# A change to a kernel

A Trainium2 kernel in raw Bass. Each change is traced through the code before it is run; then its result is given, and at the end why.

## The inputs

From the reference program:

~~~python
D_MODEL = 1024
BATCH = 1
SEQ = 512
DEPTH = 2
GRID_W = 64
CTX_LEN = 256
N_EVEN = (DEPTH + 1) // 2
N_ODD = DEPTH // 2
EPS = 1e-6
ROPE_THETA = 10000.0
CONV_K = 5
Q_BLOCK = 128
DN_HEADS = 8
DN_DK = 128
DN_DV = 128
DN_CHUNK = 64
SSD_HEADS = 16
SSD_HEAD_DIM = 64
SSD_GROUPS = 2
SSD_STATE = 128
SSD_CHUNK = 128
SSD_INNER = SSD_HEADS * SSD_HEAD_DIM
DA_HEADS = 8
DA_DIM = 64
MLA_HEADS = 8
MLA_Q_RANK = 512
MLA_KV_RANK = 256
MLA_NOPE = 128
MLA_ROPE = 64
MLA_V = 128
FFN_HIDDEN = ((8 * D_MODEL + 3 * 256 - 1) // (3 * 256)) * 256
DN_QK = DN_HEADS * DN_DK
DN_VW = DN_HEADS * DN_DV
SSD_BC = SSD_GROUPS * SSD_STATE
EV_CONV = 2 * DN_QK + DN_VW + SSD_INNER + 2 * SSD_BC
EV_GATE = DN_VW + SSD_INNER
EV_SMALL = 4 * DN_HEADS + 2 * SSD_HEADS
EV_IN = EV_CONV + EV_GATE + EV_SMALL
EV_CONV_SPLITS = [DN_QK, 2 * DN_QK, 2 * DN_QK + DN_VW, 2 * DN_QK + DN_VW + SSD_INNER, 2 * DN_QK + DN_VW + SSD_INNER + SSD_BC]
EV_MIX = DN_VW + SSD_INNER
DA_QK = DA_HEADS * 2 * DA_DIM
~~~

The reference program's inputs, by name, type and shape:

~~~text
x: float32 [1, 512, 1024]
c: float32 [1, 1024]
ctx: float32 [1, 256, 1024]
c_ctx: float32 [1024]
ada_w: float32 [2, 1024, 6144]
ada_b: float32 [2, 6144]
norm_mix: float32 [2, 1024]
norm_ffn: float32 [2, 1024]
ffn_w_in: float32 [2, 1024, 5632]
ffn_w_out: float32 [2, 2816, 1024]
ev_w_in: float32 [1, 1024, 6720]
ev_conv_w: float32 [1, 5, 4608]
ev_conv_b: float32 [1, 4608]
dn_a_log: float32 [1, 2, 8]
dn_dt_bias: float32 [1, 2, 8]
dn_norm: float32 [1, 128]
ssd_a_log: float32 [1, 2, 16]
ssd_dt_bias: float32 [1, 2, 16]
ssd_d: float32 [1, 16]
ssd_norm: float32 [1, 1024]
ev_w_out: float32 [1, 2048, 1024]
od_w_in: float32 [1, 1024, 3904]
da_q_norm: float32 [1, 64]
da_k_norm: float32 [1, 64]
da_lambda: float32 [1, 4, 64]
da_sub_norm: float32 [1, 128]
mla_q_a_norm: float32 [1, 512]
mla_w_uq: float32 [1, 512, 1536]
mla_kv_a_norm: float32 [1, 256]
mla_w_ukv: float32 [1, 256, 2048]
mla_q_norm: float32 [1, 192]
mla_k_norm: float32 [1, 192]
od_w_out: float32 [1, 2048, 1024]
~~~

## The kernel

This version passes the check below. Parts that the changes do not touch are left out, as marked.

~~~python
import math
from contextlib import ExitStack
import numpy as np
import concourse.bass as bass
from concourse import mybir
P = 128
D = 1024
KD = D // P
LAT = 512
CTX = 256
T = LAT + CTX
HALF = T // 2
# ... lines 13 to 68 left out
ADA_FIRST = 8
# ... lines 70 to 76 stand in the diff
    out = np.zeros((P, C_ALL), np.float32)
# ... lines 78 to 97 left out
def schedule():
    table, slab, use, chunk = {}, 0, 0, 0
    stages = [("in0", 26, 1), ("out0", 8, 0)]
# ... lines 101 to 107 stand in the diff
        slab += n
# ... lines 109 to 115 stand in the diff
SITEMS = ((0, 4), (0, 5), (1, 4), (1, 5), (0, 0), (0, 3), (0, 1), (0, 2), (1, 0), (1, 3), (1, 1), (1, 2))
SUNITS = {0: (0, 0), 1: (0, 1), 2: (1, 0), 3: (1, 1), 4: (0, 2), 6: (0, 3), 7: (0, 4), 8: (0, 5), 9: (1, 2), 10: (1, 3), 11: (1, 4),
          12: (1, 5)}
SFIN = {2: ((0, 4),), 3: ((0, 5),), 4: ((1, 4),), 5: ((1, 5),), 8: ((0, 1),), 9: ((0, 2),), 10: ((0, 0),), 11: ((0, 3),),
# ... lines 120 to 123 left out
SQUARED0 = {r: sum(len(SQUARED[x]) for x in range(1, r)) for r in (1, 2, 3)}
ADDED = {r: [(k, parts) for k, parts in SQUARED[r] if 0 < k < KD - 1] for r in (1, 2, 3)}
# ... lines 126 to 132 stand in the diff
          "ss_su": ("rec_su", 20), "ss_ssum": ("dn_ss", 2), "sd_turn": ("dn_x6", 12), "sd_bc": ("dn_y5", 12), "sd_tok": ("dn_kv", 24),
# ... lines 134 to 144 left out
def small_vectors(a):
    v = np.zeros((P, SMALL), np.float32)
    def put(col, src):
        src = np.asarray(src).reshape(-1, P)
# ... lines 149 to 163 left out
    for col, src in ((V_DAQ, a["da_q_norm"]), (V_DAK, a["da_k_norm"]),
                     (V_MQR, a["mla_q_norm"][:, P:P + 64]), (V_MKR, a["mla_k_norm"][:, P:P + 64])):
# ... lines 166 to 177 left out
def slabs(a):
    S = schedule()
# ... lines 180 to 190 left out
    cols("out0", by_row(a["ev_w_out"][0]), 8, P)
# ... lines 192 to 199 stand in the diff
    cols("qk1", w1, 8, 256)
# ... lines 201 to 210 left out
    gate = np.zeros((P, KD, P), np.float32)
    gate[:, :, 0:64] = w0[:, :, EV_MAIN:EV_IN]
    return out, gate.reshape(P, KD * P)
def ada_blocks(w):
# ... lines 215 to 219 left out
    rows = np.asarray(w).transpose(0, 2, 1).reshape(48, 2, P, D).transpose(0, 2, 1, 3)
# ... lines 221 to 223 left out
def build(nc, a, out, scr):
    f32, f32r = mybir.dt.float32, mybir.dt.float32r
    ALU, ACT, AX = mybir.AluOpType, mybir.ActivationFunctionType, mybir.AxisListType
    ds = bass.ds
    S = schedule()
    whole = ExitStack()
    table = {}
    def sig(name):
        name = SHARED[name][0] if name in SHARED else name
        if name not in table:
            table[name] = whole.enter_context(nc.semaphore(name))
        return table[name]
    def past(name):
        return SHARED[name][1] if name in SHARED else 0
    def tile(stack, name, shape, dt=f32):
        return stack.enter_context(nc.sbuf_tensor(name, [P] + shape, dt))
    with whole:
# ... lines 241 to 246 left out
        raw = [raws[:, j, :] for j in range(2)]
# ... lines 248 to 253 left out
        gone = tile(whole, "gone", [36 * 48])
# ... lines 255 to 258 left out
        ps = whole.enter_context(nc.psum_tensor("ps", [P, 8, 512], f32))
# ... lines 260 to 268 left out
        def banks(b, n, w):
            return ps[:, b:b + n, :].rearrange("p b n -> p (b n)")[:, 0:w]
        def halved(pair):
            return ps[:, 2 * pair:2 * pair + 2, 0:HALF]
        def in_halves(t):
            return t.rearrange("p (x n) -> p x n", x=2)
# ... lines 275 to 277 left out
        Wh = [tile(gemm, f"Wh{j}", [2048], f32r) for j in range(2)]
        Wl = [tile(gemm, f"Wl{j}", [2048], f32r) for j in range(2)]
        with ExitStack() as st:
            Hh, Hl = tile(st, "Hh", [KD, T], f32r), tile(st, "Hl", [KD, T], f32r)
# ... lines 282 to 298 left out
            with ExitStack() as s2:
# ... lines 300 to 306 stand in the diff
                uh, ul = ([tile(s2, f"{n}{j}", [T], f32r) for j in range(2)] for n in ("uh", "ul"))
                tile(s2, "unused", [1024])
# ... lines 309 to 365 left out
        def place(name, kb, shape, dt=f32):
            with ExitStack() as st:
                if kb:
                    tile(st, f"{name}_at", [256 * kb])
                return tile(st, name, shape, dt)
# ... lines 371 to 380 left out
        cbd = place("cbd", 14, [P + NT * 32])
        cbf, dte = cbd[:, 0:P], cbd[:, P:P + NT * 32].rearrange("p (t n) -> p t n", t=NT)
# ... lines 383 to 388 stand in the diff
        das, dak, mkh, mkl, mqh, mql, mrs = ([place(f"{n}{j}", at + (b0, b1)[j], shape, f32r) for j in range(2)] for n, at, b0, b1, shape in (
# ... lines 390 to 402 left out
        def loop(eng, n, body, first=0):
            if n - 1 > first:
                with eng.Fori(first, n - 1) as i:
                    body(i, False)
            body(n - 1, True)
# ... lines 408 to 414 left out
        def wide(t, k=KD, w=256):
            return t[:, 0:k * w].rearrange("p (k n) -> p k n", k=k)
        def load_slab(sp, n, i):
            w = width(n, i)
            sp.wait_ge(sig("slab_lo"), 2 * i + n + 1)
            for x in range(2):
                h = slice(x * w // 2, (x + 1) * w // 2)
                src = a["slabs"][n + 2 * i, :, h] if type(i) is int else \
                    a["slabs"][ds(2 * i + n, 1), :, h].rearrange("a p n -> p (a n)")
                sp.dma_start(raw[n % 2][:, h], src).then_inc(sig(f"slab_in{n % 2}"), 16)
        def width(n, i):
            n = n + 2 * i if type(i) is int else n
            if n == S["lat1"][0] + 3 or S["uq1"][0] <= n < S["ukv1"][0]:
# ... lines 428 to 434 stand in the diff
            if before is not None:
                act.wait_ge(sig("gemm_done"), before)
            nc.scalar.activation(Wh[n % 2][:, 0:w], raw[n % 2][:, 0:w], ACT.Copy).then_inc(sig("slab_hi"), 1)
        def lo_slab(pool, n, i):
            w = width(n, i)
            pool.wait_ge(sig("slab_hi"), 2 * i + n + 1)
            nc.gpsimd.tensor_tensor(Wl[n % 2][:, 0:w], raw[n % 2][:, 0:w], Wh[n % 2][:, 0:w].bitcast(f32),
                                    ALU.subtract).then_inc(sig("slab_lo"), 1)
# ... lines 443 to 461 left out
        def slab_ready(pe, n, i):
            pe.wait_ge(sig("slab_lo"), 2 * i + n + 3)
        def pe_wide(pe, name, k, hh, hl, w, ready=None, r=None):
# ... lines 465 to 479 left out
            def body(i, last, slabs=(0, 1)):
                for jj in slabs:
# ... lines 482 to 484 left out
                    for cc in range(2):
                        lw, ll = wide(Wh[slot], k), wide(Wl[slot], k)
                        ins = product(pe, cc, 2 * i + u0 + jj,
                                      lambda c: (lw[:, c, cc * P:(cc + 1) * P], ll[:, c, cc * P:(cc + 1) * P]),
                                      lambda c, t0, t1: (hh[:, c, t0:t1], hl[:, c, t0:t1]), k, w,
                                      ready=ready if jj == 0 and cc == 0 else None)
# ... lines 491 to 497 stand in the diff
            if r == 2:
                pe.wait_ge(sig("ada_taken"), ADA_ROWED + 32)
# ... lines 500 to 503 left out
        def pe_out(pe, name, r, tokens, w, order=None, arrived=None):
            n0, ns, u0, c0 = S[name]
            def chunk(k, j, **more):
                lw, ll = wide(Wh[(n0 + k) % 2], 16, P), wide(Wl[(n0 + k) % 2], 16, P)
                def ready(s):
# ... lines 509 to 532 left out
        def first_mixed(pe, k, s0, s1):
            n0, ns, u0, c0 = S["out0"]
# ... lines 535 to 542 left out
            product(pe, k, u0 if s0 == 0 else None, lambda c: (lw[:, c, :], ll[:, c, :]), mixed_tokens, 16, T,
# ... lines 544 to 562 stand in the diff
                chunk(k, k, use=u0 + k // 2)
# ... lines 564 to 571 left out
        def normed(pe, r):
            return lambda s: pe.wait_ge(sig(("lo_even", "lo_odd")[s % 2]), 4 * r + s // 2 + 1)
        def pe_rows(pe, name, k, hh, hl):
            n0, ns, u0, c0 = S[name]
            def body(i, last):
# ... lines 577 to 619 left out
            def step(c):
                normed(pe, 0)(c)
                if c == 0:
                    pe.wait_ge(sig("gate_lo"), 1)
                    slab_ready(pe, 0, 0)
                    for cc in range(2):
                        pe.wait_ge(sig(f"gemm_evac{cc}"), 1)
                for cc, (h, l) in enumerate(((wide(Wh[0]), wide(Wl[0])), (wide(gWh, KD, P), wide(gWl, KD, P)))):
                    wh, wl = h[:, c, 0:P], l[:, c, 0:P]
                    for b, _, t0, t1 in EVEN:
                        o = ps[:, 2 * cc + b, 0:HALF]
                        nc.tensor.matmul(o, wh, Hh[:, c, t0:t1], start=(c == 0), stop=False)
                        nc.tensor.matmul(o, wh, Hl[:, c, t0:t1], start=False, stop=False)
                        ins = nc.tensor.matmul(o, wl, Hh[:, c, t0:t1], start=False, stop=(c == KD - 1))
                    if c == KD - 1:
                        ins.then_inc(sig("gates_done" if cc else "gemm_done"), 1)
# ... lines 636 to 981 left out
        UNITS = []
        for first, n, w, span, gain, r in ((0, 8, LAT, 64, V_DAQ, 0), (8, 8, T, 64, V_DAK, 1), (36, 1, T, 64, V_MKR, 3),
                                           (16, 8, LAT, P, V_MQN, None), (24, 4, LAT, 64, V_MQR, 2), (28, 8, T, P, V_MKN, None)):
# ... lines 985 to 1073 left out
        ITEMS = []
        for hh in range(2):
# ... lines 1076 to 1083 left out
        def pe_attention(pe):
# ... lines 1085 to 1144 left out
            def turn(i, first, last):
                for n in range(12):
                    if not (last and n == 11):
                        scores(i, n + 1)
                    two, one = ((i, n - x) if n >= x else (i - 1, n - x + 12) for x in (2, 1))
# ... lines 1150 to 1164 left out
            turned(3, 11, 0)
# ... lines 1166 to 1180 stand in the diff
                if k >= 2:
# ... lines 1182 to 1204 left out
        def pairbank(pair, w):
            return banks(2 * pair, 2, w)
        def act_sums(act, r, w, wides, ready=None, weights=None):
# ... lines 1208 to 1258 left out
        def act_out(act, name, r):
# ... lines 1260 to 1272 left out
            for k in range(KD):
# ... lines 1274 to 1276 left out
                if k in (1, 4):
                    act.wait_ge(sig(f"gemm_evac{k // 4}"), u0 + 5)
                    act_square(act, r, 8 + k // 4)
            hi_slab(act, n0 + 9, 0, before=c0 + 8)
            act_root(act, r, 1)
# ... lines 1282 to 1288 stand in the diff
            for s in range(3):
                hi_slab(act, n0 + s + 1, 0, before=c0 + 2 * s)
# ... lines 1291 to 1305 left out
        def act_stage(act, name, evac, prefetch=True, begun=False):
            n0, ns, _, c0 = S[name]
            def body(i, last, taken=False):
                for jj in range(2):
                    if not (last and jj == 1 and not prefetch) and not (taken and jj == 0):
                        hi_slab(act, n0 + jj + 1, i, before=4 * i + c0 + 2 * jj)
                    if evac:
# ... lines 1313 to 1319 stand in the diff
                act.wait_ge(sig("gemm_done"), 4 * i + c0 + 2 * jj + cc + 1)
# ... lines 1321 to 1328 left out
                nc.scalar.activation(ybuf[cc][:, 0:770], ubuf[cc][:, 0:770], ACT.Copy, scale=vec[:, ds(V_TAP + m, 1)])\
                    .then_inc(sig("tap0"), 1)
# ... lines 1331 to 1514 left out
        def act_ssd(act):
# ... lines 1516 to 1621 left out
            for c in range(8, 16):
# ... lines 1623 to 1632 stand in the diff
            u, per, half, _ = late_chunk(name, i, jj)
            act.wait_ge(sig("late_c"), past("late_c") + 2)
            for c in range(per):
                j = c if per == 2 else jj
# ... lines 1637 to 1669 stand in the diff
                act.wait_ge(sig("at_m"), past("at_m") + 12 * i + n + 1)
# ... lines 1671 to 1845 left out
                    act.sem_inc(sig("gemm_evac1"), 1)
# ... lines 1847 to 1854 left out
        def pool_stage(pool, name, prefetch=True, first=0):
            n0, ns, _, c0 = S[name]
            def body(i, last):
                for jj in range(2):
                    if not (last and jj == 1 and not prefetch):
                        lo_slab(pool, n0 + jj + 1, i)
            loop(pool, ns // 2, body, first)
# ... lines 1862 to 1953 left out
        def pool_ssd(pool):
# ... lines 1955 to 1993 left out
            for i in range(-1, max(SFIN) + 1):
# ... lines 1995 to 2004 left out
# ... lines 2005 to 2010 stand in the diff
# ... lines 2011 to 2015 left out
            nc.gpsimd.tensor_tensor(gWl[:, :], graw[:, :], gWh[:, :].bitcast(f32), ALU.subtract).then_inc(sig("gate_lo"), 1)
# ... lines 2017 to 2019 left out
            pool.wait_ge(sig("lo_even"), 4)
            pool.wait_ge(sig("lo_odd"), 4)
            for j in range(2):
                for e in (0, 514, 772):
                    nc.gpsimd.memset(ubuf[j][:, e:e + 2], 0.0).then_inc(sig("edges"), 1)
# ... lines 2025 to 2034 left out
# ... lines 2035 to 2043 stand in the diff
            pool.wait_ge(sig("at_pv"), past("at_pv") + 45)
            lo_slab(pool, S["out1"][0], 0)
# ... lines 2046 to 2108 left out
        def dve_ada(dve, u, half, j, x):
# ... lines 2110 to 2115 left out
            if x:
                dve.wait_ge(sig("ada_taken"), 2 * u + ADA_TAKEN + 2)
                nc.vector.tensor_tensor(mod[:, :, ds(u + 16, 1)], macc[:, :, j:j + 1],
                                        vec[:, ds(u + 16, 1)].unsqueeze(1).broadcast_to([P, 2, 1]), ALU.add).then_inc(sig("mod_evac"), 1)
        def dve_late(dve, name, i, jj):
            if name not in LATE:
# ... lines 2122 to 2128 stand in the diff
                dve.wait_ge(sig(f"ada_in{j}"), 8 * ADA_FIRST + 16 * (ADA_IN0 - ADA_FIRST) + 16 * half + 16)
# ... lines 2130 to 2136 stand in the diff
            nc.vector.tensor_tensor(mod[:, 0:two, ds(u + 2 * ADA_IN0, per)], macc[:, 0:two, at],
                                    vec[:, ds(u + 2 * ADA_IN0, per)].unsqueeze(1).broadcast_to([P, two, per]), ALU.add)\
                .then_inc(sig("mod_evac"), 1)
        def dve_mod_first(dve, b):
            dve.wait_ge(sig("ada_sum"), b + 1)
            nc.vector.tensor_tensor(mod[:, :, b:b + 9:8], ps[:, 6 + b % 2, 0:4].rearrange("p (c x) -> p x c", x=2),
                                    vec[:, b:b + 9:8].unsqueeze(1).broadcast_to([P, 2, 2]), ALU.add).then_inc(sig("mod_evac"), 1)
# ... lines 2144 to 2420 left out
                nc.vector.tensor_tensor(Wl[n % 2][:, :], raw[n % 2][:, :], Wh[n % 2][:, :].bitcast(f32), ALU.subtract).then_inc(sig("slab_lo"), 1)
# ... lines 2422 to 2471 left out
        def residual(dve, use, pair, layer, part, k, w, cols=None):
            dve.wait_ge(sig("gemm_done"), use)
            c = 48 * layer + 8 * part
            for b, at, t0, t1 in cols or (((0, 0, 0, HALF), (1, 0, HALF, LAT), (1, LAT - HALF, LAT, T)) if w == T else ((0, 0, 0, w),)):
                x = xT[:, ds(k, 1), t0:t1].rearrange("p a t -> p (a t)")
                mod = modc if t0 >= LAT else modl
                ins = nc.vector.scalar_tensor_tensor(x, ps[:, 2 * pair + b, at:at + t1 - t0], mod[:, ds(k + c, 1)], x, ALU.mult, ALU.add)
            ins.then_inc(sig(f"gemm_evac{pair}"), 1)
# ... lines 2480 to 2496 left out
        def dve_out(dve, name, r, layer, w):
            n0, ns, u0, c0 = S[name]
# ... lines 2499 to 2513 left out
# ... lines 2514 to 2520 stand in the diff
# ... lines 2521 to 2528 left out
            def between(k):
                if k < 2:
                    residual_half(dve, 2, 1, 6 + k, k, 0, 5, c0 + 7 + k)
# ... lines 2532 to 2569 stand in the diff
                w, z, e = chunk_width(x), SQUARES.index(x), STORED.index(x)
# ... lines 2571 to 2691 left out
            dve.sem_inc(sig("gemm_evac0"), 1)
            dve.sem_inc(sig("gemm_evac1"), 1)
# ... lines 2694 to 2751 left out
        def sp_stage(sp, name, start=0):
            n0, ns, _, c0 = S[name]
            with sp.Fori(start, ns // 2) as i:
# ... lines 2755 to 2761 stand in the diff
            if b >= 2:
                sp.wait_ge(sig("ada_rows"), b - 1)
            sp.dma_start(ada[b % 2][:, :], a["ada"][b]).then_inc(sig(f"ada_in{b % 2}"), 16)
        def load_ada_turn(sp, u):
# ... lines 2766 to 2769 left out
            sp.dma_start(ada[u % 2][:, 0:D], a["ada"][ADA_FIRST + u // 2, :, (u % 2) * D:(u % 2) * D + D]).then_inc(sig(f"ada_in{u % 2}"), 16)
# ... lines 2771 to 2773 left out
        def sync_program(sp):
# ... lines 2775 to 2894 left out
            for i in range(1, 4):
                for hh in range(2):
# ... lines 2897 to 2904 left out
                    for x in range(2):
# ... lines 2906 to 2912 stand in the diff
            sp.wait_ge(sig("out_done"), past("out_done") + 16 * KD)
# ... lines 2914 to 2974 left out
def kernel(**inputs):
    import concourse.bacc as bacc
# ... lines 2977 to 2983 stand in the diff
              "xT": np.ascontiguousarray(tokens.T).reshape(KD, P, T), "consts": constants(),
              "cond": np.broadcast_to(np.stack([host["c"][0], host["c_ctx"]]), (P, 2, D))}
# ... lines 2986 to 2998 left out
~~~

## The check

Each version is built for the chip and then run in the instruction-level simulator with its race detector on. The run must end, and the outputs must be finite and agree with the reference within bounds. A version can fail by a data race, a semaphore race, a deadlock, NaN or inf, wrong values, a read of memory that it has not written, or a refusal by the build. The simulator fills memory that was never written with NaN and refuses most reads of bytes that still belong to an earlier tile.

## Change 1, to the kernel above

~~~diff
--- before.py
+++ after.py
@@ -70,7 +70,9 @@
 ADA_IN0 = 24
 ADA_TAKEN = 2 + ADA_FIRST
 ADA_ROWED = ADA_TAKEN + 4 * (ADA_IN0 - ADA_FIRST)
-LATE = {"fi00": (0, 2, 0), "fo00": (12, 1, 6), "fi01": (16, 2, 10), "fo01": (32, 1, 18), "fi02": (36, 2, 22)}
+LATE = {"fi01": (0, 1, 0), "fo01": (4, 1, 4), "fi02": (8, 1, 8), "fo02": (12, 1, 12), "fi03": (16, 2, 16), "fo03": (24, 1, 20),
+        "fi04": (28, 2, 24), "fo04": (36, 1, 28), "fi05": (40, 2, 32)}
+BOTH = ("fi01", "fo01", "fi02", "fo02")
 def constants():
     i = np.arange(P)
     lower, upper = i[:, None] <= i[None, :], i[:, None] >= i[None, :]
@@ -101,7 +103,7 @@
     for layer in (0, 1):
         if layer:
             stages += [("qk1", 8, 1), ("lat1", 4, 1), ("dv1", 4, 1), ("uq1", 6, 1), ("ukv1", 8, 1), ("out1", 8, 0)]
-        for g, n in enumerate(GROUPS):
+        for g, n in enumerate(GROUPS[layer]):
             stages += [(f"fi{layer}{g}", n, 1), (f"fo{layer}{g}", 4, 1)]
     for name, n, wide in stages:
         table[name] = (slab, n, use, chunk)
@@ -109,7 +111,7 @@
         chunk += (2 * n if wide else n) - (name == "lat1")
         use += n if wide else n // 2
     return table
-GROUPS = (8, 8, 6)
+GROUPS = ((2, 4, 4, 4, 4, 4), (8, 8, 6))
 ATT_ORDER = (8, 9, 10, 0, 11, 1, 12, 2, 13, 3, 14, 4, 15, 5, 6, 7)
 ORDER = ((4, 5, 0, 1, 2, 3), (5, 4, 3, 2, 1, 0))
 INTRA = (4, 5, 0, 3, 1, 2)
@@ -126,7 +128,9 @@
 ADDED0 = {r: sum(len(ADDED[x]) for x in range(1, r)) for r in (1, 2, 3)}
 SPLIT0 = {r: sum(KD - WHOLE[x] for x in range(1, r)) for r in (1, 2, 3)}
 NORM_OF = {1: (0, 3, V_NFFN), 2: (1, 0, V_NMIX + 8), 3: (1, 3, V_NFFN + 8)}
-SHARED = {"dn_oq": ("graw_in", 16), "out_done": ("x_in0", 16), "kr_in": ("x_in2", 16), "un_hi": ("rstd_ln", 1), "un_lo": ("rstd_done", 1), "uh0": ("sd_in0", 48), "uh1": ("sd_in1", 48), "dn_z": ("gate_exp", 4), "dn_w": ("edges", 6),
+SHARED = {"st_s": ("sq_done", 8), "st_hi": ("sq_used", 8), "st_lo": ("sq_used2", 8), "st_done": ("hi_done", 8), "st_m1": ("mod_done", 8),
+          "st_u": ("lo_even", 4), "st_v": ("lo_odd", 4), "st_sl": ("mdl_shift", 4), "st_hd": ("tap0", 36), "t_b": ("cum_sums", 1),
+          "t_hi": ("cum_ready", 6), "t_lo": ("ld_dz", 32), "dn_oq": ("graw_in", 16), "out_done": ("x_in0", 16), "kr_in": ("x_in2", 16), "un_hi": ("rstd_ln", 1), "un_lo": ("rstd_done", 1), "uh0": ("sd_in0", 48), "uh1": ("sd_in1", 48), "dn_z": ("gate_exp", 4), "dn_w": ("edges", 6),
           "dn_r6": ("gate_hi", 1), "dn_tx0": ("silu_c", 2), "late_c": ("gate_hi", 3), "dn_yy": ("cum_exp", 3), "dn_tx1": ("gate_rows", 1), "dn_qk": ("gates_done", 1),
           "dn_kc": ("gate_turned", 1), "dn_sv": ("gate_step", 26), "dn_ks": ("gate_lo", 1), "dn_kr": ("lam_step", 1),
           "sd_tr": ("dn_tr", 12), "sd_d": ("dn_d", 12), "sd_y": ("dn_kk", 12), "ss_ch": ("rec_ks", 20),
@@ -192,8 +196,8 @@
     cols("out1", by_row(a["od_w_out"][0]), 8, P)
     for layer in range(2):
         fi, fo = by_row(a["ffn_w_in"][layer]).reshape(P, KD, 2, HIDDEN), by_row(a["ffn_w_out"][layer])
-        for g, n in enumerate(GROUPS):
-            c0 = sum(GROUPS[:g])
+        for g, n in enumerate(GROUPS[layer]):
+            c0 = sum(GROUPS[layer][:g])
             for s in range(n):
                 put(S[f"fi{layer}{g}"][0] + s, fi[:, :, :, P * (c0 + s):P * (c0 + s + 1)])
             cols(f"fo{layer}{g}", fo[:, c0:c0 + n], 4, 256)
@@ -300,7 +304,6 @@
                 Gh, Gl = tile(s2, "Gh", [8, T], f32r), tile(s2, "Gl", [8, T], f32r)
                 sgb = [tile(s2, f"sgb{j}", [T]) for j in range(2)]
                 hdb = [tile(s2, f"hdb{j}", [T]) for j in range(2)]
-                adl = tile(s2, "adl", [2, D])
             with ExitStack() as s2:
                 ebuf = [tile(s2, f"ebuf{j}", [T]) for j in range(4)]
                 usq, urs = ([tile(s2, f"{n}{j}", [T]) for j in range(2)] for n in ("usq", "urs"))
@@ -383,6 +386,13 @@
         grows, heads_of = place("grows", 32, [T], f32r), place("heads_of", 72, [32 * 64], f32r)
         MhL, MhC = place("MhL", 32, [16, LAT], f32r), place("MhC", 80, [16, CTX], f32r)
         MlL, MlC = place("MlL", 64, [8, LAT], f32r), place("MlC", 96, [8, CTX], f32r)
+        G0h, G0l = place("G0h", 80, [4, T], f32r), place("G0l", 92, [4, T], f32r)
+        Tb = [tuple(place(f"T{n}{j}", 104 + 12 * j + 6 * x, [4, HALF], f32r) for x, n in enumerate("hl")) for j in range(3)]
+        sg, hd, adl = place("sg", 140, [T]), place("hd", 143, [T]), place("adl", 146, [2, D])
+        first_sum, gate_sum, up_sum = place("first_sum", 154, [HALF])[:, :], gone[:, 0:HALF], gone[:, HALF:T]
+        junk = place("junk", 140, [D])[:, :]
+        weight_sums = {1: place("sum1", 30, [512])[:, :], 3: place("sum3", 14, [512])[:, :], 6: gone[:, T:T + 512]}
+        spare = [place(f"spare{j}", kb, [2, HALF])[:, :, :] for j, kb in enumerate((86, 89, 98, 101))]
         sx = [xT[:, 4 * g:4 * g + 4, :] for g in range(2)]
         sflat = raws[:, :, :].rearrange("p a n -> p (a n)")
         sB, sC = ([sflat[:, 2048 * x + g * T:2048 * x + (g + 1) * T] for g in range(2)] for x in range(2))
@@ -428,7 +438,11 @@
                 return 1024
             if S["ukv1"][0] <= n < S["out1"][0]:
                 return 512
-            return 256 * GROUPS[2] if any(S[f"fo{l}2"][0] <= n < S[f"fo{l}2"][0] + 4 for l in (0, 1)) else 2048
+            for l in (0, 1):
+                for g, m in enumerate(GROUPS[l]):
+                    if S[f"fo{l}{g}"][0] <= n < S[f"fo{l}{g}"][0] + 4:
+                        return 256 * m
+            return 2048
         def hi_slab(act, n, i, before=None):
             w = width(n, i)
             act.wait_ge(sig(f"slab_in{n % 2}"), 32 * i + 32 * (n // 2 + 1))
@@ -491,7 +505,8 @@
             if r:
                 halves()
                 body(0, False, (1,))
-            loop(pe, ns // 2, body, 1 if r else 0)
+            if ns > 2:
+                loop(pe, ns // 2, body, 1 if r else 0)
         def pe_part_sum(pe, r, x):
             t0, t1 = HALVES[r][x]
             o = ps[:, 6 + x, 0:t1 - t0]
@@ -544,19 +559,19 @@
                     ready=lambda s: pe.wait_ge(sig("mix_lo"), past("mix_lo") + s + 1), cols=BY_STREAM,
                     done="gemm_done" if s1 == 16 else None, span=(s0, s1))
         def pe_fo_split(pe):
-            n0, ns, u0, c0 = S["fo02"]
-            first, n = sum(GROUPS[:2]), GROUPS[2]
+            n0, ns, u0, c0 = S["fo05"]
+            first, n = sum(GROUPS[0][:5]), GROUPS[0][5]
             def chunk(k, j, **more):
                 slot = (n0 + k // 2) % 2
                 lw, ll = wide(Wh[slot], n), wide(Wl[slot], n)
                 def ready(s):
                     if j == 0:
                         pe.wait_ge(sig("hid_lo"), first + s + 1)
-                    if (j, s) == (8, 5):
+                    if (j, s) == (8, n - 1):
                         pe_part_sum(pe, 2, 0)
                 at = (k % 2) * P
                 product(pe, k % 2, lhs=lambda c: (lw[:, c, at:at + P], ll[:, c, at:at + P]),
-                        rhs=lambda c, t0, t1: (Gh[:, c, t0:t1], Gl[:, c, t0:t1]), k=n, w=T, ready=ready, **more)
+                        rhs=lambda c, t0, t1: (G0h[:, c, t0:t1], G0l[:, c, t0:t1]), k=n, w=T, ready=ready, **more)
             for k in range(4):
                 if k % 2 == 0:
                     slab_ready(pe, n0 + k // 2, 0)
@@ -1166,15 +1181,70 @@
             output(3, 10, len(groups_of(10)) - 1)
             rest(3, 11)
             output(3, 11, len(groups_of(11)) - 1)
+        HI_ORDER = (0, 1, 4, 2, 3, 5, 6)
+        SLOT = (2, 3, 0, 1, 6, 4, 5)
+        SEVEN = (0, 1, 2, 3, 0, 2, 3)
+        FIRST = S["fi01"][0]
+        def slab_of(x):
+            return S[f"fi0{x // 4 + 1}"][0] + x % 4
+        def piece(t, q):
+            j = SLOT[q]
+            return t[j // 4][:, 512 * (j % 4):512 * (j % 4) + 512]
+        def quarter(n, q):
+            half, rows = {0: (0, 0), 2: (0, 1), 4: (1, 0), 5: (1, 1)}[q]
+            return wide(raw[n % 2])[:, 4 * half:4 * half + 4, P * rows:P * rows + P]
+        def by_k(t):
+            return t.rearrange("p (k n) -> p k n", k=4)
+        def source(n, q):
+            return by_k(weight_sums[q]) if q in weight_sums else quarter(n, q)
+        late_sum = gone[:, 0:T].rearrange("p (k n) -> p k n", k=2)
+        def token_sum(b, j):
+            return late_sum if (b, j) == (1, 3) else spare[j]
+        def seven_tokens(q, k):
+            if q in (1, 2, 3):
+                return tuple(t[:, k, :] for t in Tb[q - 1])
+            c, t0 = {0: (k, 0), 4: (4 + k, 0), 5: (k, HALF), 6: (4 + k, HALF)}[q]
+            return Hh[:, c, t0:t0 + HALF], Hl[:, c, t0:t0 + HALF]
+        def pe_seven(pe, grp):
+            n0, ns, u0, c0 = S[f"fi0{grp}"]
+            for s in range(ns):
+                x = 4 * (grp - 1) + s
+                for q, bank in enumerate(SEVEN):
+                    if q < 6:
+                        pe.wait_ge(sig("st_lo"), past("st_lo") + (6 * x + (q if s else HI_ORDER.index(q)) + 1))
+                    else:
+                        slab_ready(pe, n0 + s, 0)
+                    if q == 0:
+                        pe.wait_ge(sig("gemm_evac0"), u0 + s + 1)
+                    if q == 2:
+                        pe.wait_ge(sig("gemm_evac1"), u0 + s + 1)
+                    if q == 4:
+                        pe.wait_ge(sig("st_m1"), past("st_m1") + x + 1)
+                    if q >= 5:
+                        pe.wait_ge(sig("st_u"), past("st_u") + 4 * x + 2 * q - 8)
+                    if x == 0 and q in (1, 2, 3, 5):
+                        pe.wait_ge(sig("t_lo"), past("t_lo") + (8 if q == 5 else 6))
+                    h, l, o = piece(Wh, q), piece(Wl, q), ps[:, bank, 0:HALF]
+                    for k in range(4):
+                        at = slice(P * k, P * k + P)
+                        th, tl = seven_tokens(q, k)
+                        nc.tensor.matmul(o, h[:, at], th, start=(k == 0), stop=False)
+                        nc.tensor.matmul(o, h[:, at], tl, start=False, stop=False)
+                        ins = nc.tensor.matmul(o, l[:, at], th, start=False, stop=(k == 3))
+                    ins.then_inc(sig("st_done" if q < 5 else "gemm_done"), 1)
         def pe_ffn(pe, layer, w):
             hh, hl = (H1h, H1l) if layer else (Hh, Hl)
-            for grp, n in enumerate(GROUPS):
-                pe_wide(pe, f"fi{layer}{grp}", KD, hh, hl, w, r=None if grp else 2 * layer + 1)
-                first = 22 * layer + sum(GROUPS[:grp])
-                if (layer, grp) == (0, 2):
+            gh, gl = (Gh, Gl) if layer else (G0h, G0l)
+            for grp, n in enumerate(GROUPS[layer]):
+                if layer or not grp:
+                    pe_wide(pe, f"fi{layer}{grp}", KD, hh, hl, w, r=None if grp else 2 * layer + 1)
+                else:
+                    pe_seven(pe, grp)
+                first = 22 * layer + sum(GROUPS[layer][:grp])
+                if (layer, grp) == (0, 5):
                     pe_fo_split(pe)
                 else:
-                    pe_wide(pe, f"fo{layer}{grp}", n, Gh, Gl, w, ready=lambda s: pe.wait_ge(sig("hid_lo"), first + s + 1))
+                    pe_wide(pe, f"fo{layer}{grp}", n, gh, gl, w, ready=lambda s: pe.wait_ge(sig("hid_lo"), first + s + 1))
         def att_arrived(pe, s):
             for k in {0: (0,), 1: (1,), 2: (2,), 4: (3,), 6: (4,), 8: (5,), 10: (6,), 12: (7,)}.get(s, ()):
                 pe.wait_ge(sig("an_sq"), past("an_sq") + k + 1)
@@ -1282,7 +1352,7 @@
             for k in range(KD):
                 act_part_high(act, r, 1, k)
         def act_fo_split(act):
-            n0, ns, u0, c0 = S["fo02"]
+            n0, ns, u0, c0 = S["fo05"]
             def squared(k):
                 act.wait_ge(sig(f"gemm_evac{k % 2}"), u0 + k // 2 + 2)
                 act_square(act, 2, k if k < 4 else 4 + k)
@@ -1313,7 +1383,8 @@
                         evac(i, jj, S[name][2])
             if begun:
                 body(0, False, True)
-            loop(act, ns // 2, body, int(begun))
+            if ns > 2 or not begun:
+                loop(act, ns // 2, body, int(begun))
         def act_in0(act, gates):
             n0, ns, u0, c0 = S["in0"]
             def copy_out(i, jj, cc):
@@ -1623,10 +1694,9 @@
                 mixed_high(c)
         def late_chunk(name, i, jj):
             first, per, call = LATE[name]
-            i = i - 1 if name == "fi00" else i
             return first + per * (2 * i + jj), per, first // 2 + (2 * i + jj if per == 2 else i), call + 2 * i + jj
         def late_taken(name, u):
-            return ADA_ROWED + (2 * u if name in ("fi00", "fo00") else 16 + u)
+            return ADA_ROWED + (2 * u if name in BOTH else 16 + u)
         def act_late(act, name, i, jj):
             if name not in LATE:
                 return
@@ -1637,33 +1707,93 @@
                 act.wait_ge(sig("ada_taken"), late_taken(name, u + c - 1))
                 act.dma_start(adl[:, j, :].unsqueeze(1), a["ada"].rearrange("b p n -> p b n")[:, ds(ADA_IN0 + half, 1), j * D:(j + 1) * D])\
                     .then_inc(sig(f"ada_in{j}"), 16)
+        def act_piece(act, x, q):
+            n, s = slab_of(x), x % 4
+            c0 = S[f"fi0{x // 4 + 1}"][3]
+            if q in (0, 4, 5):
+                act.wait_ge(sig(f"slab_in{n % 2}"), 32 * (n // 2 + 1))
+            else:
+                act.wait_ge(sig("st_s"), past("st_s") + 4 * x + {3: 1, 1: 2, 2: 3, 6: 4}[q])
+            if s and q < 5:
+                act.wait_ge(sig("st_done"), past("st_done") + 5 * x - 4 + q)
+            elif s or q in (2, 3, 5, 6):
+                act.wait_ge(sig("gemm_done"), c0 + 2 * s + q - 6 if s else c0 - 2 if q < 4 else c0)
+            src = source(n, q)
+            nc.scalar.activation(by_k(piece(Wh, q)), src, ACT.Copy).then_inc(sig("st_hi" if q < 6 else "slab_hi"), 1)
+        def act_tokens(act, b, js):
+            for j in js:
+                dst = Hh[:, 2 * b:2 * b + 2, HALF:T] if j == 3 else Tb[j][0][:, 2 * b:2 * b + 2, :]
+                act.wait_ge(sig("t_b"), past("t_b") + 8 * b + (6, 3, 5, 8)[j])
+                nc.scalar.activation(dst, token_sum(b, j), ACT.Copy).then_inc(sig("t_hi"), 1)
+        def act_seven(act, grp):
+            n0, ns, u0, c0 = S[f"fi0{grp}"]
+            for s in range(ns):
+                x = 4 * (grp - 1) + s
+                act.wait_ge(sig("st_done"), past("st_done") + 5 * x + 1)
+                nc.scalar.activation(first_sum, ps[:, 0, 0:HALF], ACT.Copy).then_inc(sig("st_m1"), 1)
+                if s + 1 < ns:
+                    for q in range(4):
+                        act_piece(act, x + 1, q)
+                else:
+                    act.wait_ge(sig("st_done"), past("st_done") + 5 * x + 4)
+                    hi_slab(act, n0 + ns, 0)
+                act.wait_ge(sig("gemm_evac0"), u0 + s + 2)
+                nc.scalar.activation(sg[:, 0:HALF], first_sum, ACT.Silu).then_inc(sig("st_sl"), 1)
+                if s + 1 < ns:
+                    act_piece(act, x + 1, 4)
+                    act_piece(act, x + 1, 5)
+                act.wait_ge(sig("gemm_evac1"), u0 + s + 2)
+                nc.scalar.activation(sg[:, HALF:T], gate_sum, ACT.Silu).then_inc(sig("st_sl"), 1)
+                if s + 1 < ns:
+                    act_piece(act, x + 1, 6)
+                act.wait_ge(sig("st_hd"), past("st_hd") + 2 * x + 2)
+                nc.scalar.activation(G0h[:, s, :], hd[:, :], ACT.Copy).then_inc(sig("hid_hi"), 1)
+                act_late(act, f"fi0{grp}", s // 2, s % 2)
         def act_ffn(act, layer, w):
-            for grp, n in enumerate(GROUPS):
+            gh = Gh if layer else G0h
+            for grp, n in enumerate(GROUPS[layer]):
                 name = f"fi{layer}{grp}"
                 def hidden(i, jj, u0):
+                    gate, prod = (sgb[jj], hdb[jj]) if layer else (sg, hd)
                     act.wait_ge(sig("gemm_done"), 4 * i + S[name][3] + 2 * jj + 1)
                     act.wait_ge(sig("gemm_evac1"), 2 * i + u0 + jj)
-                    by_halves = w == T and not (grp == 0 and jj == 0 and type(i) is int and i == 0)
-                    nc.scalar.activation(in_halves(sgb[jj][:, :]) if by_halves else sgb[jj][:, 0:w], halved(0) if by_halves else pairbank(0, w),
+                    by_halves = w == T and jj
+                    nc.scalar.activation(in_halves(gate[:, :]) if by_halves else gate[:, 0:w], halved(0) if by_halves else pairbank(0, w),
                                          ACT.Silu).then_inc(sig("gemm_evac0"), 1)
+                    if not layer:
+                        act_tokens(act, jj, (1, 2, 0))
                     act.wait_ge(sig("gemm_evac1"), 2 * i + u0 + jj + 2)
-                    nc.scalar.activation(Gh[:, ds(2 * i + jj, 1), 0:w], hdb[jj][:, 0:w].unsqueeze(1), ACT.Copy)\
+                    nc.scalar.activation(gh[:, ds(2 * i + jj, 1), 0:w], prod[:, 0:w].unsqueeze(1), ACT.Copy)\
                         .then_inc(sig("hid_hi"), 1)
-                    if name != "fi00" or type(i) is not int or i:
-                        act_late(act, name, i, jj)
-                    elif jj == 0:
+                    if layer:
+                        return
+                    if jj == 0:
                         act.wait_ge(sig("nq_ld"), 16)
                         act.dma_start(adl[:, :, :], a["cond"]).then_inc(sig("small_in"), 16)
                     else:
                         act.wait_ge(sig("small_in"), 64)
                         for x in range(2):
                             nc.scalar.activation(banks(4 + 2 * x, 2, D), adl[:, x, :], ACT.Silu).then_inc(sig("late_c"), 1)
-                act_stage(act, name, hidden, begun=(grp == 0))
-                if (layer, grp) == (0, 2):
+                        act.wait_ge(sig("gemm_done"), S["fo00"][3])
+                        for b in range(2):
+                            act_tokens(act, b, (3,))
+                if layer or not grp:
+                    act_stage(act, name, hidden, begun=(grp == 0))
+                else:
+                    act_seven(act, grp)
+                if (layer, grp) == (0, 5):
                     act_fo_split(act)
+                elif layer:
+                    act_stage(act, f"fo{layer}{grp}", None, prefetch=grp < 2)
                 else:
-                    act_stage(act, f"fo{layer}{grp}", None if layer else lambda i, jj, u0: act_late(act, f"fo0{grp}", i, jj),
-                              prefetch=not (layer and grp == 2))
+                    def evac(i, jj, u0):
+                        if type(i) is int and (i, jj) == (1, 1):
+                            for q in (0, 1, 4):
+                                act_piece(act, 4 * grp, q)
+                        act_late(act, f"fo0{grp}", i, jj)
+                    act_stage(act, f"fo0{grp}", evac, prefetch=False)
+                    for q in (2, 3, 5, 6):
+                        act_piece(act, 4 * grp, q)
         def act_attention(act):
             def exps(i, n):
                 kind, hh, x = ITEMS[n % 12]
@@ -2005,6 +2135,38 @@
                 scaled(i + 1, 1)
                 for x in SFIN.get(i, ()):
                     gated(x)
+        def pool_piece(pool, x, q):
+            n = slab_of(x)
+            if q < 6:
+                pool.wait_ge(sig("st_hi"), past("st_hi") + (6 * x + HI_ORDER.index(q) + 1 if x % 4 == 0 else 6 * x + q + 1))
+            else:
+                pool.wait_ge(sig("slab_hi"), n + 1)
+            nc.gpsimd.tensor_tensor(by_k(piece(Wl, q)), source(n, q), by_k(piece(Wh, q)).bitcast(f32), ALU.subtract)\
+                .then_inc(sig("st_lo" if q < 6 else "slab_lo"), 1)
+        def pool_tokens(pool, b, js, done):
+            for y, j in enumerate(js):
+                h, l = (Hh[:, 2 * b:2 * b + 2, HALF:T], Hl[:, 2 * b:2 * b + 2, HALF:T]) if j == 3 else \
+                    (Tb[j][0][:, 2 * b:2 * b + 2, :], Tb[j][1][:, 2 * b:2 * b + 2, :])
+                pool.wait_ge(sig("t_hi"), past("t_hi") + done + y + 1)
+                nc.gpsimd.tensor_tensor(l, token_sum(b, j), h.bitcast(f32), ALU.subtract).then_inc(sig("t_lo"), 1)
+        def pool_ffn0(pool):
+            lo_slab(pool, S["fi00"][0] + 1, 0)
+            fo = S["fo00"][0]
+            lo_slab(pool, fo, 0)
+            pool_tokens(pool, 0, (1, 2, 0), 0)
+            pool_tokens(pool, 1, (1, 2, 0), 3)
+            lo_slab(pool, fo + 1, 0)
+            pool_tokens(pool, 0, (3,), 6)
+            pool_tokens(pool, 1, (3,), 7)
+            lo_slab(pool, fo + 2, 0)
+            lo_slab(pool, fo + 3, 0)
+            for grp in range(1, 6):
+                for s in range(4):
+                    for q in HI_ORDER if s == 0 else range(7):
+                        pool_piece(pool, 4 * grp - 4 + s, q)
+                fo = S[f"fo0{grp}"][0]
+                lo_slab(pool, fo, 0)
+                pool_stage(pool, f"fo0{grp}", prefetch=(grp == 5))
         def gpsimd_program(pool):
             pool.sem_inc(sig("slab_lo"), 2)
             nc.gpsimd.memset(ones, 1.0).then_inc(sig("ones_set"), 1)
@@ -2035,9 +2197,7 @@
             pool_ssd(pool)
             lo_slab(pool, S["out0"][0] + 2, 0)
             pool_stage(pool, "out0", first=1)
-            for grp in range(3):
-                pool_stage(pool, f"fi0{grp}")
-                pool_stage(pool, f"fo0{grp}")
+            pool_ffn0(pool)
             for name in ("qk1", "lat1", "dv1", "uq1", "ukv1"):
                 pool_stage(pool, name, prefetch=(name != "ukv1"))
             phase_end(pool, "pool", 9)
@@ -2122,7 +2282,7 @@
                 return
             u, per, half, call = late_chunk(name, i, jj)
             done = 2 + 2 * ADA_IN0 - ADA_FIRST
-            two = 2 if name in ("fi00", "fo00") else 1
+            two = 2 if name in BOTH else 1
             dve.wait_ge(sig("mod_evac"), call + done)
             for c in range(per):
                 j = c if per == 2 else jj
@@ -2130,7 +2290,7 @@
                 for x in range(two):
                     dve.wait_ge(sig("ada_taken"), late_taken(name, u + c) + x)
                     v = adl[:, j, :]
-                    nc.vector.scalar_tensor_tensor(gone[:, 0:D] if x < two - 1 else v, v, 1.0, banks(4 + 2 * x, 2, D), ALU.mult, ALU.mult,
+                    nc.vector.scalar_tensor_tensor(junk if x < two - 1 else v, v, 1.0, banks(4 + 2 * x, 2, D), ALU.mult, ALU.mult,
                                                    accum_out=macc[:, x, j:j + 1]).then_inc(sig("ada_taken"), 1)
             dve.wait_ge(sig("ada_taken"), late_taken(name, u + per))
             at = slice(0, 2) if per == 2 else slice(jj, jj + 1)
@@ -2514,7 +2674,7 @@
             dve_part(dve, r, 0, between)
             dve_part(dve, r, 1)
         def dve_fo_split(dve):
-            n0, ns, u0, c0 = S["fo02"]
+            n0, ns, u0, c0 = S["fo05"]
             dve_gains(dve, 2)
             for k in range(4):
                 residual(dve, c0 + k + 1, k % 2, 0, 5, k, T)
@@ -2532,38 +2692,124 @@
                 if k in (2, 4):
                     dve_added(dve, 2, 4 + k // 2, 1)
             dve_part(dve, 2, 0, between)
+        def dve_tokens(dve, b):
+            def half(c, t0):
+                return tuple(t[:, c + 2 * b:c + 2 * b + 2, t0:t0 + HALF].bitcast(f32) for t in (Hh, Hl))
+            def step(n, after, o, x, y, op, free=None):
+                if after:
+                    dve.wait_ge(sig("t_b"), past("t_b") + 8 * b + after)
+                if b and free:
+                    dve.wait_ge(sig("t_lo"), past("t_lo") + free)
+                nc.vector.tensor_tensor(o, x, y, op).then_inc(sig("t_b"), 1)
+            t = [token_sum(b, j) for j in range(4)]
+            step(1, 0, t[1], *half(4, HALF), ALU.add, 1)
+            step(2, 0, t[2], *half(0, HALF), ALU.add, 2)
+            step(3, 2, t[1], t[1], t[2], ALU.subtract)
+            step(4, 0, t[0], *half(0, 0), ALU.add, 3)
+            step(5, 4, t[2], t[2], t[0], ALU.subtract)
+            step(6, 5, t[0], t[1], t[0], ALU.add)
+            step(7, 0, t[3], *half(4, 0), ALU.add)
+            step(8, 7, t[3], t[3], t[0], ALU.subtract)
+        def dve_sums(dve, x, js):
+            n = slab_of(x)
+            a11, a12, a21, a22 = (quarter(n, q) for q in (0, 4, 2, 5))
+            for j in js:
+                if j == 0:
+                    dve.wait_ge(sig(f"slab_in{n % 2}"), 32 * (n // 2 + 1))
+                    if x:
+                        dve.wait_ge(sig("st_lo"), past("st_lo") + 6 * x)
+                    ins = nc.vector.tensor_tensor(by_k(weight_sums[3]), a21, a22, ALU.add)
+                if j == 1:
+                    dve.wait_ge(sig("st_s"), past("st_s") + 4 * x + 1)
+                    ins = nc.vector.tensor_tensor(by_k(weight_sums[1]), by_k(weight_sums[3]), a11, ALU.subtract)
+                if j == 2:
+                    ins = nc.vector.tensor_tensor(a21, a11, a21, ALU.subtract)
+                if j == 3:
+                    dve.wait_ge(sig("st_s"), past("st_s") + 4 * x + 2)
+                    dve.wait_ge(sig("slab_lo"), n + 2)
+                    ins = nc.vector.tensor_tensor(by_k(weight_sums[6]), a12, by_k(weight_sums[1]), ALU.subtract)
+                ins.then_inc(sig("st_s"), 1)
+        def dve_seven(dve, grp):
+            n0, ns, u0, c0 = S[f"fi0{grp}"]
+            for s in range(ns):
+                x = 4 * (grp - 1) + s
+                more = s + 1 < ns
+                if more:
+                    dve_sums(dve, x + 1, (0, 1, 2))
+                if x == 0:
+                    dve.wait_ge(sig("t_lo"), past("t_lo") + 8)
+                dve.wait_ge(sig("st_m1"), past("st_m1") + x + 1)
+                dve.wait_ge(sig("st_done"), past("st_done") + 5 * x + 2)
+                nc.vector.tensor_tensor(gate_sum, first_sum, ps[:, 1, 0:HALF], ALU.add).then_inc(sig("st_u"), 1)
+                dve.wait_ge(sig("st_done"), past("st_done") + 5 * x + 3)
+                dve.wait_ge(sig("st_u"), past("st_u") + 4 * x + 1)
+                nc.vector.tensor_tensor(up_sum, gate_sum, ps[:, 2, 0:HALF], ALU.add).then_inc(sig("st_u"), 1)
+                if more:
+                    dve_sums(dve, x + 1, (3,))
+                dve.wait_ge(sig("st_done"), past("st_done") + 5 * x + 4)
+                dve.wait_ge(sig("st_u"), past("st_u") + 4 * x + 2)
+                nc.vector.tensor_tensor(hd[:, HALF:T], up_sum, ps[:, 3, 0:HALF], ALU.add).then_inc(sig("st_u"), 1)
+                nc.vector.tensor_tensor(gate_sum, gate_sum, ps[:, 3, 0:HALF], ALU.add).then_inc(sig("st_u"), 1)
+                dve_late(dve, f"fi0{grp}", s // 2, s % 2)
+                dve.wait_ge(sig("st_done"), past("st_done") + 5 * x + 5)
+                nc.vector.tensor_tensor(first_sum, first_sum, ps[:, 0, 0:HALF], ALU.add).then_inc(sig("gemm_evac0"), 1)
+                dve.wait_ge(sig("gemm_done"), c0 + 2 * s + 1)
+                nc.vector.tensor_tensor(hd[:, 0:HALF], up_sum, ps[:, 2, 0:HALF], ALU.add).then_inc(sig("st_v"), 1)
+                dve.wait_ge(sig("st_sl"), past("st_sl") + 2 * x + 1)
+                dve.wait_ge(sig("st_v"), past("st_v") + x + 1)
+                nc.vector.tensor_tensor(hd[:, 0:HALF], hd[:, 0:HALF], sg[:, 0:HALF], ALU.mult).then_inc(sig("st_hd"), 1)
+                dve.wait_ge(sig("gemm_done"), c0 + 2 * s + 2)
+                dve.wait_ge(sig("st_u"), past("st_u") + 4 * x + 4)
+                nc.vector.tensor_tensor(gate_sum, gate_sum, ps[:, 3, 0:HALF], ALU.add).then_inc(sig("gemm_evac1"), 1)
+                dve.wait_ge(sig("st_sl"), past("st_sl") + 2 * x + 2)
+                nc.vector.tensor_tensor(hd[:, HALF:T], hd[:, HALF:T], sg[:, HALF:T], ALU.mult).then_inc(sig("st_hd"), 1)
+                dve.wait_ge(sig("hid_hi"), 2 + x + 1)
+                nc.vector.tensor_tensor(G0l[:, s, :], hd[:, :], G0h[:, s, :].bitcast(f32), ALU.subtract).then_inc(sig("hid_lo"), 1)
         def dve_ffn(dve, layer, w):
-            for grp, n in enumerate(GROUPS):
-                first = 22 * layer + sum(GROUPS[:grp])
+            gh, gl = (Gh, Gl) if layer else (G0h, G0l)
+            for grp, n in enumerate(GROUPS[layer]):
+                first = 22 * layer + sum(GROUPS[layer][:grp])
                 n0, ns, u0, c0 = S[f"fi{layer}{grp}"]
-                def hidden(i, late):
+                def hidden(i):
                     for jj in range(2):
+                        gate, prod = (sgb[jj], hdb[jj]) if layer else (sg, hd)
+                        if not layer:
+                            dve_tokens(dve, jj)
                         dve.wait_ge(sig("gemm_done"), 4 * i + c0 + 2 * jj + 2)
                         dve.wait_ge(sig("gemm_evac0"), 2 * i + u0 + jj + 2)
-                        if w == T and not (grp == 0 and jj == 0 and type(i) is int and i == 0):
-                            ins = nc.vector.tensor_tensor(in_halves(hdb[jj][:, :]), in_halves(sgb[jj][:, :]), halved(1), ALU.mult)
+                        if w == T and jj:
+                            ins = nc.vector.tensor_tensor(in_halves(prod[:, :]), in_halves(gate[:, :]), halved(1), ALU.mult)
                         else:
-                            ins = nc.vector.tensor_tensor(hdb[jj][:, 0:w], sgb[jj][:, 0:w], pairbank(1, w), ALU.mult)
+                            ins = nc.vector.tensor_tensor(prod[:, 0:w], gate[:, 0:w], pairbank(1, w), ALU.mult)
                         ins.then_inc(sig("gemm_evac1"), 1)
                         dve.wait_ge(sig("hid_hi"), 2 * i + first + jj + 1)
-                        nc.vector.tensor_tensor(Gl[:, ds(2 * i + jj, 1), 0:w], hdb[jj][:, 0:w].unsqueeze(1),
-                                                Gh[:, ds(2 * i + jj, 1), 0:w].bitcast(f32), ALU.subtract).then_inc(sig("hid_lo"), 1)
-                        if late:
-                            dve_late(dve, f"fi{layer}{grp}", i, jj)
-                if grp == 0:
-                    hidden(0, False)
-                with dve.Fori(int(grp == 0), n // 2) as i:
-                    hidden(i, not layer)
-                if (layer, grp) == (0, 2):
+                        nc.vector.tensor_tensor(gl[:, ds(2 * i + jj, 1), 0:w], prod[:, 0:w].unsqueeze(1),
+                                                gh[:, ds(2 * i + jj, 1), 0:w].bitcast(f32), ALU.subtract).then_inc(sig("hid_lo"), 1)
+                if layer:
+                    if grp == 0:
+                        hidden(0)
+                    with dve.Fori(int(grp == 0), n // 2) as i:
+                        hidden(i)
+                elif grp == 0:
+                    hidden(0)
+                else:
+                    dve_seven(dve, grp)
+                if (layer, grp) == (0, 5):
                     dve_fo_split(dve)
                     continue
                 n0, ns, u0, c0 = S[f"fo{layer}{grp}"]
-                with dve.Fori(0, 2) as i:
-                    for jj in range(2):
-                        for cc in range(2):
-                            residual(dve, 4 * i + c0 + 2 * jj + cc + 1, cc, layer, 5, 4 * i + 2 * jj + cc, w)
-                        if not layer:
-                            dve_late(dve, f"fo0{grp}", i, jj)
+                if layer:
+                    with dve.Fori(0, 2) as i:
+                        for jj in range(2):
+                            for cc in range(2):
+                                residual(dve, 4 * i + c0 + 2 * jj + cc + 1, cc, layer, 5, 4 * i + 2 * jj + cc, w)
+                    continue
+                for k in range(KD):
+                    residual(dve, c0 + k + 1, k % 2, 0, 5, k, w)
+                    if k == 4:
+                        dve_sums(dve, 4 * grp, (0, 1, 2, 3))
+                    if k % 2:
+                        dve_late(dve, f"fo0{grp}", k // 4, k // 2 % 2)
         def dve_qkv1(dve):
             def squared(x):
                 name, n, cc, kind, m, use, chunk = x
@@ -2755,7 +3001,7 @@
                 for jj in range(2):
                     load_slab(sp, n0 + jj, i)
         def sp_ffn(sp, layer):
-            for grp in range(len(GROUPS)):
+            for grp in range(len(GROUPS[layer])):
                 sp_stage(sp, f"fi{layer}{grp}")
                 sp_stage(sp, f"fo{layer}{grp}")
         def load_ada(sp, b):
@@ -2906,7 +3152,7 @@
                         head_values(sp, i, hh, x)
             sp_stage(sp, "out1", 1)
             sp_ffn(sp, 1)
-            u0 = S[f"fo1{len(GROUPS) - 1}"][2]
+            u0 = S["fo12"][2]
             for k in range(KD):
                 sp.wait_ge(sig(f"gemm_evac{k % 2}"), u0 + k // 2 + 2)
                 sp.dma_start(out[k], xT[:, k, 0:LAT]).then_inc(sig("out_done"), 16)
@@ -2977,7 +3223,7 @@
     from concourse.bass_utils import run_bass_kernel_spmd
     f32 = mybir.dt.float32
     host = {name: np.asarray(v) for name, v in inputs.items()}
-    nc = bacc.Bacc("TRN2", target_bir_lowering=False, num_devices=1)
+    nc = bacc.Bacc("TRN2", target_bir_lowering=False, num_devices=1, dynamic_dma_scratch_size=8192)
     weights, gate_w = slabs(host)
     tokens = np.concatenate([host["x"][0], host["ctx"][0]], axis=0)
     packed = {"slabs": weights, "gate_w": gate_w, "ada": ada_blocks(host["ada_w"]), "small": small_vectors(host),
~~~

### Trace

1. The hunks in order.
- `LATE`, `BOTH`: the adaLN column calls move to fi01..fi05 and fo01..fo04 (48 columns, 36 calls).
- `GROUPS` per layer: layer 0 becomes (2, 4, 4, 4, 4, 4); `schedule`, `slabs`, `width`, `sp_ffn` follow.
- `SHARED`: st_*, t_* are new counters on top of finished semaphores.
- Tiles: the in-stack `adl` goes; `G0h`, `G0l`, `Tb`, `sg`, `hd`, `adl`, `first_sum`, `junk`, `weight_sums`, `spare` come by `place`; `gone` is reused.
- `pe_wide`, `act_stage`: the loop is skipped when ns is 2.
- `pe_fo_split`, `act_fo_split`, `dve_fo_split`: fo05, with G0.
- `pe_seven`, `act_piece`, `act_seven`, `act_tokens`, `pool_piece`, `pool_tokens`, `pool_ffn0`, `dve_tokens`, `dve_sums`, `dve_seven`: seven products per slab in banks 0 to 3.
- `dve_late`: `junk` for `gone`. SP: "fo12". Build: DMA scratch 8192.

2. Is the algebra right? With a11 = q0, a12 = q4, a21 = q2's quarter, a22 = q5: sum3 = a21+a22, sum1 = sum3-a11, in place a11-a21, sum6 = a12-sum1. Tokens: t1 = b22-b12, t2 = b12-b11, t0 = t1+b11, t3 = b21-t0. Bank reads give U2 = M1+M6, U3 = U2+M7, c22 = U3+M5, c12 = U2+M5+M3, c11 = M1+M2, and c21 = U3 + a22·t3, where t3 has the sign that turns Winograd's subtraction into an addition. The values are right.

3. Do the placed tiles collide? G0h is 80 to 92 KiB and G0l 92 to 104; the spares at 86, 89, 98, 101 are rows 2 and 3 of those. fi00 and fo00 use only rows 0 and 1. The T tiles fill 104 to 140, sg 140 to 143, hd 143 to 146, adl 146 to 154, first_sum 154 to 155.5. sum3 at 14 and sum1 at 30 match the eighth 512-word pieces of Wh[1] and Wl[1] if `place` starts where Wh does; that base is in omitted lines. `SLOT` uses only seven pieces. `junk` covers sg and the first KiB of hd: sg is dead there until ACT's Silu, which waits for gemm_evac0. Growth against the space limit cannot be totalled from the printed lines.

4. Does the Wh reuse hold? Slabs: in0 26, out0 8, fi00 at 34, fo00 at 36, fi01 at 40, then groups of eight. fo slabs with n=4 are 1024 wide. For s = 0, q 0, 1, 4 take pieces 2, 3, 6, the upper halves, free during fo. q2 and q3 take Wh[0]'s lower half and wait for gemm_done c0-2, which is fo's third slab finished; q5 and q6 wait for c0. For s > 0, `5 * x - 4 + q` means the same piece of x-1 has been multiplied. All seven slots follow their last reader.

5. PSUM banks: q4 rewrites bank 0 after `st_m1`; q5 rewrites bank 2 after st_u 4x+2, which is the up_sum read; q6 rewrites bank 3 after st_u 4x+4, both reads of it. q0 waits for gemm_evac0 u0+s+1, q2 for gemm_evac1 u0+s+1. The PSUM page asks for guarding by bank, and these waits do that.

6. Late counts: fi01 has columns 0..3, calls 0..3; fo01 4..7; fo02 12..15; fi03 16..23 with calls 16..19; fi05 ends at column 47, call 35. For per = 1, half = first//2 + i and j = jj, so each `ada_in{j}` rises 16 per half. The numbering agrees between `act_late` and `dve_late`.

7. Who fills `adl` before `dve_late` reads it? ACT issues the DMA: `act.dma_start(adl[:, j, :]...).then_inc(sig(f"ada_in{j}"), 16)`. DVE waits for `8 * ADA_FIRST + 16 * (ADA_IN0 - ADA_FIRST) + 16 * half + 16` on `ada_in{j}`. With ADA_FIRST 8 and ADA_IN0 24 the base is 64 + 256 = 320: `load_ada` for 8 blocks gives 4·16 = 64 per slot, and `load_ada_turn` gives 16 blocks of 16. So fi01, s = 0 needs 336 on ada_in0, which is the DMA of `act_late(act, "fi01", 0, 0)`. The cond load into adl raises small_in, not ada_in, and fi00 and fo00 are not in `LATE`, so no earlier printed call of `act_late` does it.

8. Where does ACT reach that call? In `act_seven` it is the last line of trip s. Before it for s = 0 stand `act.wait_ge(sig("gemm_evac0"), u0 + s + 2)`, then gemm_evac1 u0+2, then `st_hd` 2x+2. gemm_evac0 stands at u0+1 on entry, as PE's q0 wait u0+s+1 shows and as fi00's DVE wait `u0 + jj + 2` after one ACT increment confirms.

9. Who raises gemm_evac0 to u0+2? Only DVE, at `first_sum, first_sum, ps[:, 0, 0:HALF], ALU.add).then_inc(sig("gemm_evac0"), 1)`. In `dve_seven` trip 0 the order is gate_sum, up_sum, dve_sums(3), hd upper half, gate_sum, then `dve_late(dve, f"fi0{grp}", s // 2, s % 2)`, and only then that line. The two st_hd increments also stand after `dve_late`.

10. Run it: x = 0. PE runs q0..q4; ACT copies M1, prepares pieces 0 to 3 of x = 1 and stops at gemm_evac0 u0+2. DVE passes st_u 1..4, enters `dve_late`, and stops at ada_in0 336. DVE waits for a DMA that ACT issues after gemm_evac0; ACT waits for a gemm_evac0 that DVE raises after the DMA. Can another engine break the ring? The printed SP loads of `ada` belong to the earlier blocks; Pool and PE raise neither semaphore in this phase. PE finishes q5 and q6 and then waits on st_lo and evac for s = 1.

11. Did the old order have this? Formerly ACT waited for gemm_evac1, copied Gh, then called `act_late`; DVE called `dve_late` only after hid_hi. DVE owed ACT nothing between. The move of `dve_late` ahead of DVE's evacuation creates the ring.

12. Can something come first? In fi00, `dve_tokens` reads Hh and Hl, which PE only reads too; the b12 overwrite waits for gemm_done of all fi00. `late_sum` in gone is protected by the t_lo 8 wait before gate_sum. The past values in `SHARED`, such as lo_even 4, rest on omitted lines and cannot be checked.

13. Weighing: the circular wait at fi01, s = 0 is certain on every schedule. The remaining doubts are the space total and the shared counts, neither of them shown at fault. The forecast is a hang: DVE at ada_in0, ACT at gemm_evac0.

Verdict before the run: it deadlocks (chance of passing: 4 in 100).

### Result

The version deadlocked.

~~~text
DeadlockException: Deadlock detected!
simulate(): machine quiescent with 53 timeline(s) still parked — deadlock:
  core 0 I-16564: parked on SemWait { wait: SyncWait { sync_type: semaphore, id: 146, ant_name: Some("gemm_evac0"), wait_mode: sem_ge_imm, wait_value: Some(38), wait_reg: None }, receive_overhead_ns: 29 }
  core 0 I-16
~~~

## Trying a fix

Step 10 found it, on steps 7 to 9: fi01 has u0 = 36, so gemm_evac0 at 38 is ACT's wait (or PE's at s = 1); the cut message names no engine. The DMA must precede that wait; moving `act_late` keeps `junk` where `sg` is dead.

~~~diff
--- before.py
+++ after.py
@@ -1732,4 +1732,5 @@
                 act.wait_ge(sig("st_done"), past("st_done") + 5 * x + 1)
                 nc.scalar.activation(first_sum, ps[:, 0, 0:HALF], ACT.Copy).then_inc(sig("st_m1"), 1)
+                act_late(act, f"fi0{grp}", s // 2, s % 2)
                 if s + 1 < ns:
                     for q in range(4):
@@ -1749,5 +1750,4 @@
                 act.wait_ge(sig("st_hd"), past("st_hd") + 2 * x + 2)
                 nc.scalar.activation(G0h[:, s, :], hd[:, :], ACT.Copy).then_inc(sig("hid_hi"), 1)
-                act_late(act, f"fi0{grp}", s // 2, s % 2)
         def act_ffn(act, layer, w):
             gh = Gh if layer else G0h
~~~

ACT now issues the adl load before its gemm_evac0 wait, so DVE passes ada_in0 336 and raises gemm_evac0 to 38. The new earlier wait on ada_taken asks only for columns of previous calls, which DVE finishes without needing the present trip of ACT. The order of the loads and their counts stay. What remains is a second fault hidden behind the hang, likely in a shared count or in the reuse of the placed tiles. Chance of passing: 66 in 100.

The patched version passed the check.

The pass confirms that no second fault hid behind the hang under this check; the patched version was not run on a chip. The patch cures the ring with one moved call, no added wait and nothing of the change undone. Its cost is that ACT now meets the `ada_taken` wait of `act_late` before it prepares the next slab's pieces. Moving `dve_late` behind DVE's `hid_hi` wait, the first kernel's order, would also break the ring, but was not tried.

## Why change 1 failed

The deciding rule comes from the code: each engine's program is in order, and both sides of the ring are semaphore waits, so an instruction that must raise one of the two semaphores may not stand behind a wait that can pass only after that rise. In the first kernel `dve_late` came after the `hid_hi` wait, when DVE owed ACT nothing. The debugging page of the Trainium skill lists unsatisfiable semaphore waits as a cause of hangs, so a chip would hang too; not run.

The trace in hindsight. The forecast before the run was right. Steps 7 to 10 decided it, and they hold; step 11 names what protected the first kernel. Step 3's base for `place`, its space total, and step 12's values in `SHARED` rested on left-out lines; the patched version passes with those lines unchanged, so under the check they do no harm.

To carry over. When a consumer's call is moved ahead of an increment in one engine's program, find the engine that issues the DMA it waits for and check that this engine does not wait, directly or through another engine, for that increment before issuing.
